# A change to a kernel

A Trainium2 kernel in raw Bass. Each change is traced through the code before it is run; then its result is given, and at the end why.

## The inputs

From the reference program:

~~~python
D_MODEL = 1024
BATCH = 1
SEQ = 256
DEPTH = 2
CHUNK = 64
N_A_LAYERS = DEPTH // 2
N_B_LAYERS = DEPTH - N_A_LAYERS
A_HEADS = 8
A_KEY_DIM = 128
A_VAL_DIM = D_MODEL // A_HEADS
A_FORGET_DIM = A_HEADS * A_KEY_DIM
A_IN_DIM = 2 * A_FORGET_DIM + 2 * D_MODEL
B_HEADS = 16
B_HEAD_DIM = D_MODEL // B_HEADS
B_DIM = B_HEADS * B_HEAD_DIM
B_PAST_CHUNKS = 8
B_BAND = (B_PAST_CHUNKS + 1) * CHUNK
REL_CLIP = 256
N_REL = REL_CLIP + CHUNK
FFN_DIM = -(-8 * D_MODEL // (3 * 256)) * 256
NORM_EPS = 1e-6
N_MOD = 6
MASK_VALUE = -1e30
MIN_FORGET = 1e-30
DEPTH_2 = 1
MEM_LEN = 256
EPS = 1e-6
HEAD_DIM = 64
ATTN_WIDTH = D_MODEL // 2
ATTN_Q_HEADS = ATTN_WIDTH // HEAD_DIM
ATTN_KV_HEADS = 2
ATTN_REP = ATTN_Q_HEADS // ATTN_KV_HEADS
KV_WIDTH = ATTN_KV_HEADS * HEAD_DIM
WINDOW = 128
ATTN_BLOCK = 128
SGU_WIDTH = D_MODEL - ATTN_WIDTH
SGU_GROUP_DIM = 64
SGU_GROUPS = SGU_WIDTH // SGU_GROUP_DIM
SGU_CHUNK = 128
IN_WIDTH = ATTN_WIDTH + 2 * KV_WIDTH + 2 * SGU_WIDTH
X_HEADS = 4
def setup_inputs(seed=0):
    out = dict(first_inputs(seed))
    for name, value in second_inputs(seed + 1).items():
        if name != "x":
            out[name + "_2"] = value
    return out
def setup_inputs(seed=0):
    import zlib
    import numpy as np
    out = dict(_drawn_inputs(seed))
    spreads = {}
    factors = {'norm_mix': 2.833,
     'a_out_norm': 3.177,
     'kv_norm': 8.0,
     'q_norm_2': 2.971,
     'attn_sinks_2': 3.686,
     'sgu_norm_2': 5.084,
     'norm_cross_2': 8.0,
     'norm_mem_2': 6.437,
     'cq_norm_2': 8.0,
     'ck_norm_2': 8.0,
     'norm_ffn_2': 8.0}
    for name, (base, spread) in spreads.items():
        noise = np.random.default_rng([zlib.crc32(name.encode()), seed]).standard_normal(out[name].shape)
        drawn = base * np.exp(spread * noise) if base else spread * noise
        out[name] = __import__('jax').numpy.asarray(drawn.astype(out[name].dtype))
    for name, factor in factors.items():
        out[name] = (out[name] * factor).astype(out[name].dtype)
    return out
~~~

## The kernel

This version passes the check below. Parts that the changes do not touch are left out, as marked.

~~~python
from contextlib import ExitStack
import concourse.bass as bass
from concourse import mybir
P = 128
ALU = mybir.AluOpType
ACT = mybir.ActivationFunctionType
F32 = mybir.dt.float32
F32R = mybir.dt.float32r
I32 = mybir.dt.int32
U8 = mybir.dt.uint8
AX = mybir.AxisListType.X
D = 1024
# ... lines 13 to 39 left out
    for name, rows in (("norm_mix", 16), ("norm_ffn", 16), ("a_lb", 8), ("kv_norm", 8), ("final_norm", 8),
                       ("norm_mix_2", 8), ("norm_cross_2", 8), ("norm_mem_2", 8), ("norm_ffn_2", 8),
                       ("a_out_norm", 1), ("out_norm_attn_2", 4), ("out_norm_sgu_2", 4), ("cq_norm_2", 2),
                       ("ck_norm_2", 2)):
        VEC[name] = at
        at += rows
    VEC["q_norm_2"], VEC["k_norm_2"] = at, at + 1
    return at + 2
ROWS2 = table2()
def plan():
    slots, pieces, jobs = [], [], {}
    turn = {"act": 0, "dve": 0}
    outs = []
    def slot(kind, matrix, at):
        slots.append({"kind": kind, "matrix": matrix, "at": at, "n": len(slots)})
        return slots[-1]
    def gemv(name, matrix, n):
        jobs[name] = [slot("gemv", matrix, 256 * i) for i in range(n)]
    def bank_of(p, engine, new):
        if new:
            outs.append(engine)
            turn[engine] += 1
        n = len(outs) - 1
        p["engine"], p["out"], p["turn"] = engine, n, turn[engine]
        p["engine_before"] = outs[n - 2] if n >= 2 else None
        p["turn_before"] = outs[:n - 1].count(outs[n - 2]) if n >= 2 else 0
        return p
    def extra(job, engine, n):
        jobs[job] = [bank_of({}, engine, True) for _ in range(n)]
    def piece(s, half, job, engine=None):
        p = {"w": len(pieces), "slot": s["n"], "half": half, "engine": engine}
        if engine:
            bank_of(p, engine, half == 0)
        s.setdefault("pieces", []).append(p["w"])
        pieces.append(p)
        jobs.setdefault(job, []).append(p)
        return p
    def linear(job, matrix, first, n, engine):
        for i in range(n):
            s = slot("lin", matrix, first + 256 * i)
            for half in range(2):
                piece(s, half, job, engine)
    stretch_slots = []
    def rows_slot():
        n, k = divmod(len(stretch_slots), DC)
        s = slot("rows", *(("mod0", 2048), ("modkv", 0), ("mod1", 0), ("mod1", 2048), ("mod1", 4096))[n])
        s["stretch"], s["k"], s["row_count"] = n, k, len(stretch_slots) + 1
        stretch_slots.append(s)
        return s
    def ffn(layer, with_gemv):
        for i in range(FFI + 1):
            if i < FFI:
                for part, engine in (("gate", "act"), ("up", "dve")):
                    s = slot("lin", f"ffn_in{layer}", 256 * i + (FFN if part == "up" else 0))
                    for half in range(2):
                        piece(s, half, f"{part}{layer}_{i}", engine)
            if i > 0:
                s = slot("out", f"ffn_out{layer}", 256 * (i - 1))
                for half in range(2):
                    piece(s, half, f"down{layer}_{i - 1}")
            if with_gemv:
                if i < FFI:
                    jobs[f"rows_ffn{i}"] = [rows_slot() for _ in range(3 if i < 2 else 2)]
    def rows_first(k):
        s = slot("rows_first", "mod0", 0)
        s["k"] = k
        return s
    jobs["rows_first"] = [rows_first(k) for k in range(DC - 1)]
    linear("zf", "a_in", D, 1, "act")
    jobs["rows_first"].append(rows_first(DC - 1))
    jobs["rows_a"] = []
# ... lines 111 to 120 stand in the diff
    ffn(0, True)
    jobs["rows_kv"] = []
    for i in range(12):
        job, matrix, first = (("kv_k", "kv", 0), ("kv_v", "kv", 0), ("b_q", "b_q", -2 * D))[i // 4]
        linear(job, matrix, first + 256 * i, 1, "act")
        if i in ROWS_AT:
            jobs["rows_kv"].append(rows_slot())
    linear("b_o", "b_o", 0, 4, "dve")
    ffn(1, False)
    linear("in2", "in2", 0, 7, "act")
    linear("ck", "ck", 0, 2, "act")
    extra("w_gate", "dve", 2)
    linear("ck", "ck", 512, 2, "act")
    linear("cv", "cv", 0, 2, "act")
    extra("w_half1", "act", 1)
    linear("cv", "cv", 512, 2, "act")
    extra("w_half0", "act", 1)
    linear("out2", "out2", 0, 4, "dve")
    linear("cq", "cq", 0, 4, "act")
    linear("co", "co", 0, 4, "dve")
    return slots, pieces, jobs
def two_blocks(nc, x, c, mod_w, mod_b, norm_mix, norm_ffn, ffn_w_in, ffn_w_out, a_w_in, a_w_out, a_lb,
               a_out_norm, kv_norm, kv_mod_w, kv_mod_b, kv_w, b_w_q, b_w_o, b_rel_bias, final_norm, mem_2,
               norm_mix_2, w_in_2, q_norm_2, k_norm_2, attn_sinks_2, sgu_norm_2, sgu_w_2, sgu_b_2,
               out_norm_attn_2, out_norm_sgu_2, w_out_2, norm_cross_2, norm_mem_2, w_cq_2, w_ck_2, w_cv_2,
               cq_norm_2, ck_norm_2, w_co_2, norm_ffn_2, w_router_group_2, w_router_expert_2, w1_2, w3_2,
               w2_2, out):
    slots, pieces, jobs = plan()
    matrices = {"mod0": mod_w[0], "mod1": mod_w[1], "modkv": kv_mod_w, "a_in": a_w_in[0], "a_out": a_w_out[0],
                "ffn_in0": ffn_w_in[0], "ffn_in1": ffn_w_in[1], "ffn_out0": ffn_w_out[0],
                "ffn_out1": ffn_w_out[1], "kv": kv_w, "b_q": b_w_q[0], "b_o": b_w_o[0], "in2": w_in_2,
                "out2": w_out_2, "ck": w_ck_2, "cv": w_cv_2, "cq": w_cq_2, "co": w_co_2}
    gemv_of = {}
    for s in slots:
        if s["kind"] == "gemv":
            gemv_of[s["n"]] = len(gemv_of)
    with ExitStack() as ctx:
        def sb(name, shape, dt=F32):
            return ctx.enter_context(nc.sbuf_tensor(name, shape, dt))
        def sem(name):
            return ctx.enter_context(nc.semaphore(name))
        ARENA = RING * SLOT + 19968
        arena = sb("arena", [P, ARENA])
        def part(at, *shape, base=RING * SLOT, rows=P):
            n = 1
            for k in shape:
                n *= k
            assert base + at + n <= ARENA
            flat = arena[0:rows, base + at:base + at + n]
            if len(shape) == 1:
                return flat
            names = "abcd"[:len(shape)]
            return flat.rearrange(f"p ({' '.join(names)}) -> p {' '.join(names)}",
                                  **{k: v for k, v in zip(names, shape)})
        ring = [arena[:, SLOT * n:SLOT * (n + 1)] for n in range(RING)]
        with ExitStack() as linear_only:
            wsplit = linear_only.enter_context(
                nc.sbuf_tensor("wsplit", [P, NBUF, 2, 1024], F32R))
            u = linear_only.enter_context(
                nc.sbuf_tensor("u", [P, 2, DC, T], F32R))
            hid = linear_only.enter_context(
                nc.sbuf_tensor("hid", [P, 2, 2, 2, T], F32R))
        late = sb("late", [P, RING * SLOT + DC * T])
        vec1 = sb("vec1", [P, 112])
        vec2 = sb("vec2", [P, ROWS2])
        ident = sb("ident", [P, P])
        ones = sb("ones", [P, P])
        mod = sb("mod", [P, 112])
        gain = sb("gain", [P, 5, DC])
        lbs = sb("lbs", [P, 4, HA])
        gsb = sb("gsb", [P, 2, 256])
# ... lines 192 to 474 left out
        def _(sp):
# ... lines 476 to 536 left out
        def _(pool):
# ... lines 538 to 606 left out
        def _(act):
# ... lines 608 to 626 left out
            def squares(name, src, written, job=None):
                for n, chunks in enumerate(CHUNKS):
                    if job and n < 4:
                        hi_upto(jobs[job][2 * n + 1]["w"] + LOOKAHEAD)
                    act.wait_ge(*written(n))
                    if n == 0:
                        for w in SQ_FREE[name]:
                            act.wait_ge(*w)
                    act.activation(sq[:, chunks, :], src[:, chunks, :], ACT.Square).then_inc(sq_done, 1)
                    if n == 0:
                        table_of(ACT.Sqrt)
            def added(job):
                return lambda n: ((h_first, ADDED[job]) if n == 3 else
                                  (lin_out["dve"], jobs[job][2 * min(n, 3)]["turn"]))
            def table_of(func):
                act.activation(stat[:, 48:49], ones[:, 0:1], func)
            def operand_hi(name, shift, after, order=range(DC)):
                i = OPERANDS[name]
                if after is not None:
                    act.wait_ge(piece_done, after + 1)
                for n, c_ in enumerate(order):
                    act.wait_ge(scaled, 8 * i + n + 1)
                    bias = shift(c_) if shift else 0.0
                    act.activation(u[:, 0, c_, :], sq[:, c_, :], ACT.Identity, bias=bias).then_inc(u_hi, 1)
            act.dma_start(c_row, c[0].rearrange("(r p) -> r p", p=P)).then_inc(ld_c, 16)
            for i, (row, n, src) in enumerate(((0, 48, mod_b[0]), (48, 16, kv_mod_b), (64, 48, mod_b[1]))):
                act.dma_start(rows1[row:row + n, :], src.rearrange("(r p) -> r p", p=P)).then_inc(ld_vec, 16)
            act.wait_ge(c_t, 1)
            act.wait_ge(const_done, 3)
            act.activation(cact[:, :, 7:8], ps[:, 1, 384:384 + DC].rearrange("p (c o) -> p c o", o=1),
                           ACT.Silu).then_inc(act_order, 1)
            for name, src in (("norm_mix", norm_mix.rearrange("l (r p) -> (l r) p", p=P)),
                              ("norm_ffn", norm_ffn.rearrange("l (r p) -> (l r) p", p=P)),
                              ("a_lb", a_lb[0].rearrange("(r p) -> r p", p=P)),
                              ("kv_norm", kv_norm.rearrange("(r p) -> r p", p=P)),
                              ("final_norm", final_norm.rearrange("(r p) -> r p", p=P)),
                              ("norm_mix_2", norm_mix_2.rearrange("(r p) -> r p", p=P)),
                              ("norm_cross_2", norm_cross_2.rearrange("(r p) -> r p", p=P)),
                              ("norm_mem_2", norm_mem_2.rearrange("(r p) -> r p", p=P)),
                              ("norm_ffn_2", norm_ffn_2.rearrange("(r p) -> r p", p=P)),
                              ("a_out_norm", a_out_norm),
                              ("out_norm_attn_2", out_norm_attn_2.rearrange("(r p) -> r p", p=P)),
                              ("out_norm_sgu_2", out_norm_sgu_2.rearrange("(r p) -> r p", p=P)),
                              ("cq_norm_2", cq_norm_2.rearrange("(r p) -> r p", p=P)),
                              ("ck_norm_2", ck_norm_2.rearrange("(r p) -> r p", p=P))):
                r0 = VEC[name]
                act.dma_start(rows2[r0:r0 + src.shape[0], :], src).then_inc(ld_vec, 16)
            for name, src in (("q_norm_2", q_norm_2), ("k_norm_2", k_norm_2)):
                r0 = VEC[name]
                for twice in range(2):
                    act.dma_start(rows2[r0:r0 + 1, 64 * twice:64 * twice + 64],
                                  src.rearrange("(r p) -> r p", r=1)).then_inc(ld_vec, 16)
            squares("mix0", h, lambda n: (setup_c, 1 + min(n, 3) // 2))
            root("mix0")
            act.wait_ge(setup_c, 5)
            act.activation(lbs[:, 3, :], lbs[:, 0, :], ACT.Exp).then_inc(act_order, 1)
            hi_upto(1)
            act.wait_ge(first_mm, DC)
            act.activation(gsb[:].rearrange("p a n -> p (a n)"), ps[:, 6, :], ACT.Copy).then_inc(rows_sb, 1)
            operand_hi("mix0", lambda c_: mod[:, c_:c_ + 1], None)
            for n, pair in enumerate(pairs("zf")):
                result(pair)
                act.activation(kd[:, 2 * n:2 * n + 2, :], bank(pair), ACT.Sigmoid).then_inc(lin_out["act"], 1)
            for n, pair in enumerate(pairs("q")):
                result(pair)
                act.activation(qA[:, 2 * n:2 * n + 2, :], bank(pair), ACT.Silu).then_inc(lin_out["act"], 1)
            for r in range(8):
                pair = jobs[("v" if r < 4 else "g") + str(r)]
                n = r % 4
                result(pair)
                if r < 4:
# ... lines 698 to 704 stand in the diff
                    gemv_rows(0)
            table_of(ACT.Sqrt)
            for b in range(2):
                act.wait_ge(a_mm, 4 * 8 + b + 1)
                act.activation(attA[:, 4 * b:4 * b + 4, 1, :],
                               ps[:, b, :].rearrange("p (h t) -> p h t", h=4), ACT.Copy).then_inc(a_x, 1)
            act.wait_ge(u_lo, 8)
            for n in range(4):
                act.wait_ge(a_o, 2 * n + 2)
                act.activation(sq[:, 2 * n:2 * n + 2, :], acc[:, 2 * n:2 * n + 2, :], ACT.Square).then_inc(a_sq, 1)
            act.wait_ge(a_var, 1)
            act.activation(stat[:, 16:32], stat[:, 0:16], ACT.Sqrt).then_inc(a_std, 1)
            for hh in range(HA):
                act.wait_ge(a_g, hh + 1)
                act.activation(u[:, 0, hh, :], sq[:, hh, :], ACT.Copy).then_inc(a_hi, 1)
            hi_upto(jobs["a_out"][0]["w"] + LOOKAHEAD)
            def ffn_act(layer, name, shift, before):
                squares(name, h, added(before), before)
                root(name)
                operand_hi(name, shift, LAST[before])
                for i in range(FFI):
                    fi = layer * FFI + i
                    pair = jobs[f"gate{layer}_{i}"]
                    result(pair)
                    if i >= 2:
                        wait_out(act, jobs[f"up{layer}_{i - 2}"][1])
                    act.activation(silu_g[:, i % 2, :, :], bank(pair), ACT.Silu).then_inc(lin_out["act"], 1)
                    for p in jobs[f"up{layer}_{i}"]:
                        hi_upto(p["w"] + LOOKAHEAD)
                    if i > 0:
                        for p in jobs[f"down{layer}_{i - 1}"]:
                            hi_upto(p["w"] + LOOKAHEAD - 1)
                    wait_out(act, jobs[f"up{layer}_{i}"][1])
                    if fi >= 2:
                        act.wait_ge(piece_done, jobs[f"down{(fi - 2) // FFI}_{(fi - 2) % FFI}"][1]["w"] + 1)
                    act.activation(hid[:, fi % 2, 0, :, :], hidden[:, i % 2, :, :], ACT.Copy).then_inc(f_hi, 1)
                    if layer == 0 and i in (4, 8):
                        act.wait_ge(rows_mm, 1 + i // 4)
                        act.activation(gsb[:].rearrange("p a n -> p (a n)"), ps[:, 7, :], ACT.Copy)\
                           .then_inc(rows_sb, 1)
                for p in jobs[f"down{layer}_{FFI - 1}"]:
                    hi_upto(p["w"] + LOOKAHEAD)
            ffn_act(0, "ffn0", lambda c_: mod[:, 24 + c_:25 + c_], "a_out")
            def attention_act(kind, hi_out, between=lambda i: None):
                first, n = FIRST[kind], COUNT[kind]
                r0, r1, every = runs(kind)
                def exps(i):
                    a = first + i
                    act.wait_ge(at_b, before_b(a + 1))
                    if i >= 2:
                        act.wait_ge(at_t, a - 1)
                    for m, r in enumerate((r0, r1)):
                        src = sc_sb[:, i % 2, r] if kind == "W" else ps[:, 2 + i % 2, r]
                        act.activation(pr_sb[:, i % 2, r], src, ACT.Exp,
                                       scale=q_rstd[:, 2 * i + m:2 * i + m + 1] if kind == "X" else 1.0,
                                       bias=small[:, 0, 2 * a + m:2 * a + m + 1],
                                       accum_out=small[:, 1, 2 * a + m:2 * a + m + 1]).then_inc(at_e, 1)
                def copy(i):
                    a = first + i
                    act.wait_ge(at_t, a + 1)
                    if i >= 2:
                        act.wait_ge(at_o, a - 1)
                    w = 128 * len(blocks(kind))
                    act.activation(pt_sb[:, i % 2, 0:w], ps[:, 4 + i % 2, 0:w], ACT.Copy).then_inc(at_pt, 1)
                def drain(i):
                    if drains(kind, i) is not None:
                        act.wait_ge(at_o, first + i + 1)
                        k, bank_ = o_bank(kind, i)
                        hi_out(i, bank_).then_inc(at_hi, 1)
                table_of(ACT.Exp)
                for i in range(n + 2):
# ... lines 776 to 952 left out
        def _(dve):
# ... lines 954 to 1003 left out
            def weighted_rows(s):
                k, total = s["k"], rows_sum[s["stretch"]]
                dve.wait_ge(slot_in[s["n"] % RING], slot_use(s["n"]))
                if k == 0:
                    dve.tensor_scalar(total, slot_dst(s), cact[:, k, 7:8], None, ALU.mult).then_inc(rows_done, 1)
                else:
                    dve.wait_ge(rows_done, s["row_count"] - 1)
                    dve.scalar_tensor_tensor(out=total, in0=slot_dst(s), scalar=cact[:, k, 7:8], in1=total,
                                             op0=ALU.mult, op1=ALU.add).then_inc(rows_done, 1)
            def add_gated(job, gate):
                for n, pair in enumerate(pairs(job)):
                    result(pair)
                    for m in range(2):
                        c_ = 2 * n + m
                        ins = dve.scalar_tensor_tensor(out=h[:, c_, :], in0=bank(pair)[:, m, :],
                                                       scalar=gate(c_) if gate else 1.0, in1=h[:, c_, :],
                                                       op0=ALU.mult, op1=ALU.add)
                        if n == 3 and m == 0:
                            ins.then_inc(h_first, 1)
                    ins.then_inc(lin_out["dve"], 1)
            dve.wait_ge(const_done, 6)
            si, ti, xi = (xor_i[:, n, :] for n in range(3))
            dve.tensor_tensor(xi.bitcast(I32), si.bitcast(I32), ti.bitcast(I32), ALU.bitwise_xor).then_inc(mask_made, 1)
            dve.tensor_tensor(si, ti.bitcast(I32), si.bitcast(I32), ALU.is_lt).then_inc(mask_made, 1)
            dve.wait_ge(mask_made, 2)
            dve.tensor_copy(ti, xi.bitcast(I32)).then_inc(mask_made, 1)
            dve.wait_ge(mask_made, 3)
            dve.scalar_tensor_tensor(out=xi, in0=si, scalar=1000.0, in1=ti, op0=ALU.mult, op1=ALU.add).then_inc(mask_made, 1)
            dve.wait_ge(mask_made, 4)
            dve.tensor_scalar(masks[:, 0, :], xi, 0.0, None, ALU.is_equal).then_inc(mask_made, 1)
            for n, H in enumerate(LEVELS):
                dve.wait_ge(mask_made, 5 + 2 * n)
                dve.tensor_scalar(ti, xi, float(H), None, ALU.is_ge).then_inc(mask_made, 1)
                dve.wait_ge(mask_made, 6 + 2 * n)
                dve.scalar_tensor_tensor(out=masks[:, n + 1, :], in0=xi, scalar=float(2 * H), in1=ti,
                                         op0=ALU.is_lt, op1=ALU.mult).then_inc(mask_made, 1)
            dve.tensor_reduce(out=fold[:], in_=ident[:].rearrange("p (g j) -> p j g", g=4)[:, 0:8, :], axis=AX,
                              op=ALU.add).then_inc(folded, 1)
            for b in range(2):
                dve.wait_ge(setup_t, 1 + b)
                dve.tensor_copy(h[:, 4 * b:4 * b + 4, :], acc[:, 4 * b:4 * b + 4, :]).then_inc(setup_c, 1)
            norm_rstd("mix0")
            dve.wait_ge(setup_t, 3)
            dve.tensor_copy(vec1[:], ps[:, 0, 0:112]).then_inc(setup_c, 1)
            dve.wait_ge(setup_t, 4)
            dve.tensor_copy(vec2[:], ps[:, 1, 0:ROWS2]).then_inc(setup_c, 1)
            lb_col = vec2[:, VEC["a_lb"]:VEC["a_lb"] + HA]
            dve.wait_ge(setup_c, 4)
            dve.tensor_tensor(lbs[:, 0, :], lb_col, lb_col, ALU.subtract).then_inc(setup_c, 1)
            dve.wait_ge(act_order, 2)
            dve.reciprocal(lbs[:, 1, :], lbs[:, 3, :]).then_inc(setup_c, 1)
            dve.wait_ge(setup_c, 6)
            dve.tensor_tensor(lbs[:, 2, :], lbs[:, 3, :], lbs[:, 1, :], ALU.mult).then_inc(setup_c, 1)
            dve.wait_ge(setup_c, 7)
            dve.tensor_tensor(lbs[:, 0, :], lbs[:, 2, :], lbs[:, 2, :], ALU.subtract).then_inc(setup_c, 1)
            dve.wait_ge(setup_c, 8)
            dve.tensor_scalar(lbs[:, 1, :], lbs[:, 0, :], -1.0, 1.0, ALU.mult, ALU.add).then_inc(setup_c, 1)
            dve.tensor_scalar(lbs[:, 2, :], lbs[:, 0, :], 1.0, -1.0, ALU.mult, ALU.add).then_inc(setup_c, 1)
            lo_upto(1)
            dve.wait_ge(gemv_col, 1)
            dve.tensor_tensor(mod[:, 0:16], modps[:, 0:16], vec1[:, 0:16], ALU.add).then_inc(mod_done, 1)
            dve.wait_ge(mod_done, 1)
            dve.scalar_tensor_tensor(out=gain[:, 0, :], in0=mod[:, 8:16], scalar=1.0,
                                     in1=vec2[:, VEC["norm_mix"]:VEC["norm_mix"] + DC],
                                     op0=ALU.add, op1=ALU.mult).then_inc(mod_done, 1)
            dve.wait_ge(mod_done, 2)
            operand("mix0", h, lambda c_: gain[:, 0, c_:c_ + 1], lambda c_: mod[:, c_:c_ + 1])
            for n, p in enumerate(jobs["zf"]):
                lo_upto(p["w"] + LOOKAHEAD)
                wait_out(dve, p)
                dve.tensor_scalar(FP[:, n, :], kd[:, n, :], lbs[:, 1, n:n + 1], lbs[:, 0, n:n + 1],
                                  ALU.mult, ALU.add).then_inc(a_prep, 1)
                dve.tensor_scalar(kA[:, n, :], kd[:, n, :], lbs[:, 2, n:n + 1], lbs[:, 1, n:n + 1],
                                  ALU.mult, ALU.add).then_inc(a_prep, 1)
                if n in (3, 5, 7):
                    weighted_rows(jobs["rows_a"][n // 2 - 1])
            dve.wait_ge(a_prep, 16)
# ... lines 1081 to 1089 stand in the diff
            def decayed(n):
                H = (LEVELS + [128])[n]
                if n > 0:
                    dve.wait_ge(a_mm, 4 * (n + 1))
                    dve.wait_ge(a_fg, 2 * n)
                dve.tensor_tensor(halves(qd, H, True), halves(qA, H, True), halves(FP, H, True), ALU.mult)\
                   .then_inc(a_dec, 1)
                dve.tensor_tensor(halves(kd, H, False), halves(kA, H, False), halves(GS, H, False), ALU.mult)\
                   .then_inc(a_dec, 1)
            def products(n):
                H = LEVELS[n]
                last = lambda upper: halves(FP, H, upper)[:, :, H - 1:H].to_broadcast([P, HA * T // (2 * H), H])
                dve.wait_ge(a_dec, 2 * n + 2)
                dve.tensor_tensor(halves(GS, H, False), halves(GS, H, False), last(True), ALU.mult)\
                   .then_inc(a_fg, 1)
                dve.wait_ge(a_fg, 2 * n + 1)
                dve.tensor_tensor(halves(FP, H, True), halves(FP, H, True), last(False), ALU.mult)\
                   .then_inc(a_fg, 1)
            def select(r):
                m = masks[:, r, :].rearrange("p (o t) -> p o t", o=1).to_broadcast([P, 4, P])
                for b in range(4):
                    dve.wait_ge(a_mm, 4 * r + b + 1)
                    dve.copy_predicated(out=attA[:, 2 * b:2 * b + 2, 0:3:2, :],
                                        mask=m.rearrange("p (h b) t -> p h b t", h=2),
                                        data=ps[:, 2 + b, :].rearrange("p (h b t) -> p h b t", h=2, b=2))\
                       .then_inc(a_cp, 1)
            decayed(0)
            products(0)
            for r in range(8):
                if r < 7:
                    for p in jobs[("v" if r < 4 else "g") + str(r)]:
                        lo_upto(p["w"] + LOOKAHEAD)
                select(r)
                if r < 7:
                    lo_upto(jobs[("v" if r + 1 < 4 else "g") + str(r + 1)][0]["w"] + LOOKAHEAD)
# ... lines 1125 to 1130 stand in the diff
            for n in range(4):
                two = slice(2 * n, 2 * n + 2)
                dve.wait_ge(a_sq, n + 1)
                dve.scalar_tensor_tensor(out=qA[:, two, :], in0=acc[:, two, :], scalar=vec("a_out_norm"),
                                         in1=gA[:, two, :], op0=ALU.mult, op1=ALU.mult).then_inc(a_t, 1)
            dve.wait_ge(a_ss, 1)
            dve.tensor_scalar(stat[:, 0:16], stps[:, 0:16], 1.0 / P, EPS, ALU.mult, ALU.add).then_inc(a_var, 1)
            dve.wait_ge(a_std, 1)
            dve.reciprocal(stat[:, 32:48], stat[:, 16:32]).then_inc(a_rs, 1)
            dve.wait_ge(a_t, 4)
            for n in range(HA + 2):
                if n < HA:
                    dve.wait_ge(a_bc, 2 * (n // 2) + 2)
                    dve.tensor_tensor(sq[:, n, :], qA[:, n, :], acc[:, n, :], ALU.mult).then_inc(a_g, 1)
                if n >= 2:
                    dve.wait_ge(a_hi, n - 1)
                    dve.tensor_tensor(u[:, 1, n - 2, :], sq[:, n - 2, :], u[:, 0, n - 2, :].bitcast(F32),
                                      ALU.subtract).then_inc(a_lo, 1)
            dve.wait_ge(gemv_col, 3)
            dve.tensor_tensor(mod[:, 16:48], modps[:, 16:48], vec1[:, 16:48], ALU.add).then_inc(mod_done, 1)
            dve.wait_ge(mod_done, 3)
            dve.scalar_tensor_tensor(out=gain[:, 1, :], in0=mod[:, 32:40], scalar=1.0,
                                     in1=vec2[:, VEC["norm_ffn"]:VEC["norm_ffn"] + DC],
                                     op0=ALU.add, op1=ALU.mult).then_inc(mod_done, 1)
            add_gated("a_out", lambda c_: mod[:, 16 + c_:17 + c_])
            def ffn_dve(layer, name, gains, shift, gate, between=lambda i: None):
                lo_upto(jobs[f"gate{layer}_0"][0]["w"] + LOOKAHEAD - 1)
                norm_rstd(name)
                operand(name, h, gains, shift)
                for i in range(FFI):
                    fi = layer * FFI + i
                    for p in jobs[f"gate{layer}_{i}"]:
                        lo_upto(p["w"] + LOOKAHEAD)
                    pair = jobs[f"up{layer}_{i}"]
                    result(pair)
                    wait_out(dve, jobs[f"gate{layer}_{i}"][0])
                    if fi >= 2:
                        dve.wait_ge(f_lo, fi - 1)
                    dve.tensor_tensor(hidden[:, i % 2, :, :], silu_g[:, i % 2, :, :], bank(pair),
                                      ALU.mult).then_inc(lin_out["dve"], 1)
                    if i > 0:
                        for p in jobs[f"down{layer}_{i - 1}"]:
                            lo_upto(p["w"] + LOOKAHEAD - 1)
                    between(i)
                    if layer == 0:
                        weighted_rows(jobs[f"rows_ffn{i}"][0])
                    dve.wait_ge(f_hi, fi + 1)
                    dve.tensor_tensor(hid[:, fi % 2, 1, :, :], hidden[:, i % 2, :, :],
                                      hid[:, fi % 2, 0, :, :].bitcast(F32), ALU.subtract).then_inc(f_lo, 1)
                    for s in jobs[f"rows_ffn{i}"][1:] if layer == 0 else ():
                        weighted_rows(s)
                lo_upto(LAST[f"down{layer}_{FFI - 1}"] + LOOKAHEAD - 1)
                for c_ in range(DC):
                    if c_ % 4 < 2:
                        dve.wait_ge(acc_bank, 2 * layer + c_ // 4 + 1)
                    else:
                        dve.wait_ge(piece_done, jobs[f"down{layer}_{FFI - 1}"][c_ // 4]["w"] + 1)
                    dve.scalar_tensor_tensor(out=h[:, c_, :], in0=acc[:, c_, :], scalar=gate(c_), in1=h[:, c_, :],
                                             op0=ALU.mult, op1=ALU.add).then_inc(acc_done, 1)
            def new_gains():
                dve.wait_ge(gemv_col, 5)
                dve.tensor_tensor(mod[:, 48:80], modps[:, 48:80], vec1[:, 48:80], ALU.add).then_inc(mod_done, 1)
                dve.wait_ge(mod_done, 5)
                for g, at, gain_of in ((2, 56, vec2[:, VEC["kv_norm"]:VEC["kv_norm"] + DC]),
                                       (3, 72, vec2[:, VEC["norm_mix"] + DC:VEC["norm_mix"] + 2 * DC])):
                    dve.scalar_tensor_tensor(out=gain[:, g, :], in0=mod[:, at:at + DC], scalar=1.0, in1=gain_of,
                                             op0=ALU.add, op1=ALU.mult).then_inc(mod_done, 1)
                dve.tensor_tensor(gain[:, 0, :], vec2[:, VEC["final_norm"]:VEC["final_norm"] + DC],
                                  vec2[:, VEC["norm_mix_2"]:VEC["norm_mix_2"] + DC], ALU.mult).then_inc(mod_done, 1)
                final = vec2[:, VEC["final_norm"]:VEC["final_norm"] + DC]
                dve.tensor_copy(weigh[:, :, 0], ones[:, 0:DC]).then_inc(mod_done, 1)
# ... lines 1202 to 1264 left out
            def splits(job):
                for n, p in enumerate(jobs[job]):
                    lo_upto(p["w"])
                    slot_no = ("kv_k", "kv_v", "b_q").index(job) * 4 + n // 2
                    if n % 2 == 1 and slot_no in ROWS_AT:
                        weighted_rows(jobs["rows_kv"][ROWS_AT.index(slot_no)])
# ... lines 1271 to 1517 left out
        def _(pe):
# ... lines 1519 to 1617 left out
                        mm.then_inc(sum_done, 1)
            def warm(pair, n):
                if pair[0]["engine_before"]:
                    pe.wait_ge(lin_out[pair[0]["engine_before"]], pair[0]["turn_before"])
                for _ in range(n):
                    pe.matmul(lin[pair[0]["out"] % 2][:, 0, :], ident[:], cact[:].rearrange("p k n -> p (k n)")[:, 0:T],
                              start=True, stop=True)
            def project(job, name, arriving, order=range(DC), follows=None):
                for n, pair in enumerate(pairs(job)):
                    if n == 0 and arriving:
                        linear_pair(pair, arriving, order)
                    else:
                        linear(pair[0], order=order)
                        linear(pair[1], order=order)
                    if n > 0:
                        sums(name, [n - 1])
                if follows:
                    warm(follows, 3)
                sums(name, [3])
                if follows:
                    warm(follows, 1)
            def spread(name):
                i = STATS[name]
                pe.wait_ge(rstd_done, i + 1)
                if i > 0:
                    pe.wait_ge(scaled, 8 * SCALED_BEFORE[name])
                for b in range(TB):
                    mm = pe.matmul(rbc[:, P * b:P * (b + 1)], stat[:, 4 + b:5 + b].to_broadcast([P, P]), ident[:],
                                   start=True, stop=True)
                mm.then_inc(bc_done, 1)
            pe.wait_ge(const_done, 4)
            pe.wait_ge(ld_c, 16)
            pe.transpose(ps[:, 1, 384:384 + DC], c_row, ident[0:DC, 0:DC]).then_inc(c_t, 1)
            pe.wait_ge(ld_x, 16)
            for c_ in range(DC):
                for b in range(TB):
                    mm = pe.transpose(acc[:, c_, P * b:P * (b + 1)], x_tok[:, b, P * c_:P * (c_ + 1)], ident[:])
                if c_ % 4 == 3:
                    mm.then_inc(setup_t, 1)
            pe.wait_ge(act_order, 1)
            first_rows(jobs["rows_first"][0:2])
            sums("mix0")
            first_rows(jobs["rows_first"][2:4])
            spread("mix0")
            first_rows(jobs["rows_first"][4:5])
            pe.wait_ge(ld_vec, 16 * 21)
            pe.transpose(ps[:, 0, 0:112], rows1[0:112, :], ident[0:112, 0:112]).then_inc(setup_t, 1)
            pe.transpose(ps[:, 1, 0:ROWS2], rows2[0:ROWS2, :], ident[0:ROWS2, 0:ROWS2]).then_inc(setup_t, 1)
            first_rows(jobs["rows_first"][5:7])
            pe.wait_ge(setup_c, 4)
            warm(jobs["zf"][0:2], 4)
            first_rows(jobs["rows_first"][7:8])
            warm(jobs["zf"][0:2], 2)
            columns(gsb[:].rearrange("p a n -> p (a n)"), 1, modps[:, 0:16]).then_inc(gemv_col, 1)
            warm(jobs["zf"][0:2], 3)
            linears(jobs["zf"] + jobs["q"], (u_lo, 0))
            def round_(r):
                q_, k_ = (qA, kA) if r == 0 else (qd, kd)
                if r == 0:
                    pe.wait_ge(a_prep, 17)
                    wait_out(pe, jobs["q"][-1])
                    pe.wait_ge(setup_c, 4)
                else:
                    pe.wait_ge(a_dec, 2 * r)
                for b in range(4):
                    if r > 0:
                        pe.wait_ge(a_cp, 4 * (r - 1) + b + 1)
                    for n in range(4):
                        hh, tb = 2 * b + n // 2, n % 2
                        mm = pe.matmul(ps[:, 2 + b, P * n:P * (n + 1)], k_[:, hh, P * tb:P * (tb + 1)],
                                       q_[:, hh, P * tb:P * (tb + 1)], start=True, stop=True)
# ... lines 1689 to 1695 stand in the diff
                    gemv(jobs[f"gemv_round{r}"])
                else:
# ... lines 1698 to 1704 stand in the diff
            column(0).then_inc(gemv_col, 1)
            pe.wait_ge(a_dec, 16)
            wait_out(pe, jobs["g7"][-1])
            for b in range(2):
                for n in range(4):
                    mm = pe.matmul(ps[:, b, P * n:P * (n + 1)], kd[:, 4 * b + n, 0:P], qd[:, 4 * b + n, P:T],
                                   start=True, stop=True)
                mm.then_inc(a_mm, 1)
            pe.wait_ge(a_x, 2)
            pe.wait_ge(a_cp, 32)
            for hh in range(HA):
                pe.matmul(acc[:, hh, :], vA[:, 0, P * hh:P * (hh + 1)], attA[:, hh, 0:2, :], start=True, stop=False)
                pe.matmul(acc[:, hh, P:T], vA[:, 1, P * hh:P * (hh + 1)], attA[:, hh, 2, :], start=False,
                          stop=True).then_inc(a_o, 1)
            for hh in range(HA):
                pe.wait_ge(a_sq, hh // 2 + 1)
                for b in range(TB):
                    mm = pe.matmul(stps[:, 2 * hh + b:2 * hh + b + 1], sq[:, hh, P * b:P * (b + 1)], ones[:, 0:1],
                                   start=True, stop=True)
            mm.then_inc(a_ss, 1)
            pe.wait_ge(a_rs, 1)
            for hh in range(HA):
                pe.wait_ge(a_t, hh // 2 + 1)
                for b in range(TB):
                    mm = pe.matmul(acc[:, hh, P * b:P * (b + 1)],
                                   stat[:, 32 + 2 * hh + b:33 + 2 * hh + b].to_broadcast([P, P]), ident[:],
                                   start=True, stop=True)
                mm.then_inc(a_bc, 1)
            project("a_out", "ffn0", (a_lo, 0), follows=jobs["gate0_0"])
            def ffn_pe(layer, name):
                spread(name)
                warm(jobs[f"gate{layer}_0"], 4)
                for i in range(FFI + 1):
                    if i < FFI:
                        if i == 0:
                            linears(jobs[f"gate{layer}_{i}"], (u_lo, 8 * OPERANDS[name]))
                        for p in jobs[f"up{layer}_{i}"] if i == 0 else jobs[f"gate{layer}_{i}"] + jobs[f"up{layer}_{i}"]:
                            linear(p)
                    if i > 0:
                        fi = layer * FFI + i - 1
                        pe.wait_ge(f_lo, fi + 1)
                        for p in jobs[f"down{layer}_{i - 1}"]:
                            pe.wait_ge(lo_done, p["w"] + 1)
                            for jj in range(4):
                                c_ = 4 * p["half"] + jj
                                for k in range(2):
                                    for n, (lo, x_) in enumerate(((0, 0), (0, 1), (1, 0))):
                                        mm = pe.matmul(acc[:, c_, :], piece_buf(p, lo)[:, k, P * jj:P * (jj + 1)],
                                                       hid[:, fi % 2, x_, k, :],
                                                       start=(i == 1 and c_ % 2 == 0 and k == 0 and n == 0),
                                                       stop=(i == FFI and k == 1 and n == 2),
                                                       skip_group_check=True)
                                if i == FFI and jj == 1:
                                    mm.then_inc(acc_bank, 1)
                            mm.then_inc(piece_done, 1)
                    if layer == 0 and i in (3, 7):
                        row_sums(1 + i // 4, ps[:, 7, :]).then_inc(rows_mm, 1)
                    elif layer == 0 and i in (4, 8):
                        pe.wait_ge(mod_done, 3)
                        columns(gsb[:].rearrange("p a n -> p (a n)"), 2 + i // 4,
                                modps[:, 32 + 4 * i:48 + 4 * i]).then_inc(gemv_col, 1)
            ffn_pe(0, "ffn0")
            def attention_pe(kind, keys, queries, values, chunks, bias=None, between=lambda i: None):
                first, n = FIRST[kind], COUNT[kind]
                def scores(i):
                    a = first + i
                    if i >= 2 and kind == "W":
                        pe.wait_ge(at_b, before_b(a - 1))
                    elif i >= 2:
                        pe.wait_ge(at_e, 2 * (a - 1))
                    o = ps[:, 2 + i % 2, :]
# ... lines 1776 to 2090 left out
def kernel(**inputs):
# ... lines 2092 to 2096 left out
    for name in _INPUTS:
        array = np.ascontiguousarray(inputs[name])
        arrays[f"in_{name}"] = array
        args.append(nc.dram_tensor(f"in_{name}", array.shape, mybir.dt.from_np(array.dtype),
# ... lines 2101 to 2105 left out
~~~

## The check

Each version is built for the chip and then run in the instruction-level simulator with its race detector on. The run must end, and the outputs must be finite and agree with the reference within bounds. A version can fail by a data race, a semaphore race, a deadlock, NaN or inf, wrong values, a read of memory that it has not written, or a refusal by the build. The simulator fills memory that was never written with NaN and refuses most reads of bytes that still belong to an earlier tile.

## Change 1, to the kernel above

~~~diff
--- before.py
+++ after.py
@@ -111,10 +111,13 @@
     for i in range(1, 8):
         job, first = (("zf", D), ("q", -D))[i // 4]
         linear(job, "a_in", first + 256 * i, 1, "act")
-        jobs["rows_a"] += [rows_slot() for _ in range(2 if i == 7 else 1)]
+        if i > 1:
+            jobs["rows_a"].append(rows_slot())
     for r in range(8):
         part, first = ("v", 2 * D) if r < 4 else ("g", 3 * D)
         linear(part + str(r), "a_in", first + 256 * (r % 4), 1, "act")
+        if r < 2:
+            jobs["rows_a"].append(rows_slot())
         gemv(f"gemv_round{r}", "mod0", 1)
         jobs[f"gemv_round{r}"][0]["at"] = 4 * D + 256 * r
     linear("a_out", "a_out", 0, 4, "dve")
@@ -698,7 +701,7 @@
                     act.activation(vA[:, :, 256 * n:256 * (n + 1)], bank(pair), ACT.Copy).then_inc(lin_out["act"], 1)
                 else:
                     act.activation(gA[:, 2 * n:2 * n + 2, :], bank(pair), ACT.Silu).then_inc(lin_out["act"], 1)
-                if r == 0:
+                if r == 2:
                     act.wait_ge(rows_mm, 1)
                     act.activation(gsb[:].rearrange("p a n -> p (a n)"), ps[:, 6, :], ACT.Copy).then_inc(rows_sb, 1)
                 elif r == 7:
@@ -1081,9 +1084,8 @@
             dve.tensor_scalar(FP, FP, MIN_FORGET, None, ALU.max).then_inc(a_prep, 1)
             for n, p in enumerate(jobs["q"]):
                 lo_upto(p["w"] + LOOKAHEAD)
-                if n % 2 == 1:
+                if n in (1, 3, 5):
                     weighted_rows(jobs["rows_a"][3 + n // 2])
-            weighted_rows(jobs["rows_a"][7])
             wait_out(dve, jobs["q"][-1])
             dve.wait_ge(a_prep, 17)
             dve.wait_ge(a_init, 3)
@@ -1125,6 +1127,8 @@
                     decayed(r + 1)
                     if r + 1 < 7:
                         products(r + 1)
+                    if r < 2:
+                        weighted_rows(jobs["rows_a"][6 + r])
             for p in jobs["g7"]:
                 lo_upto(p["w"] + LOOKAHEAD)
             wait_out(dve, jobs["g7"][-1])
@@ -1689,7 +1693,7 @@
                     mm.then_inc(a_mm, 1)
             for r in range(8):
                 pair = jobs[("v" if r < 4 else "g") + str(r)]
-                if r == 1:
+                if r == 3:
                     columns(gsb[:].rearrange("p a n -> p (a n)"), 2, modps[:, 16:32]).then_inc(gemv_col, 1)
                 if r < 4:
                     linear_tokens(pair)
@@ -1698,7 +1702,7 @@
                     linear(pair[0])
                     gemv(jobs[f"gemv_round{r}"])
                     linear(pair[1])
-                if r == 0:
+                if r == 2:
                     row_sums(0, ps[:, 6, :]).then_inc(rows_mm, 1)
                 round_(r)
             pe.wait_ge(folded, 1)
~~~

### Trace

1. The hunks, in the diff's order.
 - Plan: `rows_a` still gets eight entries. The old order was one per i=1..6 and two at i=7. The new order is one per i=2..7 (six), then one after each of `v0` and `v1`. Ring slots and load order move.
 - ACT: the copy of `ps[:, 6, :]` to `gsb`, behind `rows_mm` ≥ 1, moves from r=0 to r=2.
 - DVE, q loop: `rows_a[3..5]` stay; `[6]` and `[7]` leave.
 - DVE, round loop: `weighted_rows(rows_a[6 + r])` for r=0,1 is added after `decayed(r + 1)` and `products(r + 1)`.
 - PE: `columns(..., 2, modps[:, 16:32])` moves from r=1 to r=3.
 - PE: `row_sums(0, ps[:, 6, :])` moves from r=0 to r=2, still in front of `round_(r)`.

2. Are the eight rows of stretch 0 consistent? `rows_slot` computes `divmod(len(stretch_slots), DC)`. The eight entries of `rows_a` get n=0, k=0..7 and row_count 1..8. The following `ffn(0, True)` still starts at stretch 1. DVE calls entry 0 at zf n=3, 1 at n=5, 2 at n=7, 3, 4, 5 at q n=1, 3, 5, then 6 at r=0 and 7 at r=1. Each waits `rows_done` ≥ row_count−1, so the chain counts 0, 1, ..., 7 in program order. Arithmetic and order hold.

3. Can the early weighted rows starve on slots? At zf n=3 DVE needs entry 0, now behind zf2; before, it was behind zf1. At n=5 it needs entry 1 behind zf3, and at n=7 entry 2 behind q0. Each is a short distance beyond pieces whose splits are already requested. RING and LOOKAHEAD are in left-out lines, so the exact margin cannot be counted there.

4. Slot order near the rounds, numbering `v0` as 0: v0=0, rows_a[6]=1, gemv0=2, v1=3, rows_a[7]=4, gemv1=5, v2=6, gemv2=7, v3=8. Pieces are v0=16,17; v1=18,19; v2=20,21; v3=22,23. In DVE r=0, `lo_upto(v1[0]+LOOKAHEAD)` comes before rows_a[6] is consumed. With a lookahead of 3 that reaches piece 21, slot 6, which needs slot 6−RING free. RING=6 would need only slot 0, already split; RING=5 would need slot 1. The constant is not printed, so this gives no finding.

5. When does DVE reach rows_a[6]? In iteration r=0 it runs `select(0)` with `a_mm` ≥ 1..4, then `decayed(1)`, whose first line for n>0 is `dve.wait_ge(a_mm, 4 * (n + 1))`, so `a_mm` ≥ 8. `round_` increments `a_mm` once per b, four per round, so 8 means that `round_(1)` has finished. `round_(1)` needs `a_dec` ≥ 2, given by `decayed(0)`, and `a_cp` 1..4, given by `select(0)`. In PE r=1 nothing asks for the row sums now. `round_(1)` therefore completes, `products(1)` runs, and `weighted_rows(rows_a[6])` brings `rows_done` to 7.

6. When does DVE reach rows_a[7]? In iteration r=1, `select(1)` waits `a_mm` up to 8, which is met. Then `decayed(2)` waits `a_mm` ≥ 4·3 = 12 and `a_fg` ≥ 4. The value 12 is reached only by the fourth increment of `round_(2)`. Only after `decayed(2)` and `products(2)` is `weighted_rows(rows_a[7])` issued, bringing `rows_done` to 8.

7. What must PE do before `round_(2)`? Its body at r=2 is: `linear_tokens(pair)` and the gemv, then `if r == 2: row_sums(0, ps[:, 6, :]).then_inc(rows_mm, 1)`, then `round_(r)`. `row_sums(0)` reduces `rows_sum[0]`, the total that `weighted_rows` forms over k=0..7. Its body is left out. In the old kernel all eight DVE calls stood before the rounds, while PE ran on its own stream, so a wait on `rows_done` ≥ 8 was needed to order the read of the total after its last add. No other printed wait supplies that: at r=0 PE reaches `row_sums` before `round_(0)`, whose `a_prep` wait comes later.

8. Could another printed increment break the loop? `a_mm` is otherwise incremented only after all rounds, behind `a_dec` ≥ 16. `rows_done` is incremented in `weighted_rows`, and its eighth count for this stretch belongs to `rows_a[7]`. PE holds at `row_sums(0)` for count 8 with the value at 7. DVE holds at `decayed(2)` for `a_mm` 12 with the value at 8. Each count is issued only behind the other's wait. Timing cannot alter this: both are in-order instruction streams. If `row_sums` had no such wait, it would read a total before its last add, and in the passing version that read would have been unordered.

9. The other streams. ACT at r=2 has a wait for `rows_mm` ≥ 1, which PE never gives, so ACT stops as well, there at the latest. Had it gone on, `gsb` is written at r=2 and read by `columns` at r=3, the same one-round distance as before, with `rows_sb` unchanged in count. The earlier `gsb` contents were consumed by the first `columns` in front of zf. `ps[:, 6, :]` is bank 6; rounds use banks 2 to 5, so it does not overlap them. `modps[:, 16:32]` is still written before `gemv_col` is used for `mod[:, 16:48]`. These moves close.

10. Weighing. Slot margins depend on unseen constants and are only possible trouble. The cycle between `row_sums(0)` in front of `round_(2)` and `rows_a[7]` behind `decayed(2)` holds on every schedule, given the completion wait in `row_sums` that step 7 infers. The run is forecast to stop in round 2, with PE, DVE and ACT waiting for ever.

Verdict before the run: it deadlocks (chance of passing: 4 in 100).

### Result

The version deadlocked.

~~~text
DeadlockException: Deadlock detected!
simulate(): machine quiescent with 21 timeline(s) still parked — deadlock:
  Core 0: DVE waits for PE, PE waits for DVE.
  The program has branches, so an instruction said to be still to come may never run.
  Core 0: DVE is stuck at I-2573 (EventSemaphore, just before kernel.py:1097): a_mm (Sem150) is 8 and must be >= 12. PE I-5256 (Matmult, kernel.py:1691) would add 1, but comes 8 instructions after I-5247, where PE is stuck; 25 more instructions would add to it.
  Core 0: PE is stuck at I-5247 (Matmult, kernel.py:1600): rows_done (Sem118) is 7 and must be >= 8. DVE I-2582 (TensorScalarPtr, kernel.py:1014) would add 1, but comes 6 instructions after I-2573, where DVE is stuck; 32 more instructions would add to it.
  Core 0: PL is stuck at I-560 (DMACopy, kernel.py:555): a_lo (Sem163) is 0 and must be >= 8. DVE I-2710 (TensorTensor, kernel.py:1151) would add 1, but comes 76 instructions after I-2573, where DVE is stuck; 7 more instructions would add to it.
  Core 0: SP is stuck at I-112 (DMACopy, kernel.py:503): rows_done (Sem118) is 7 and must be >= 8. DVE I-2582 (TensorScalarPtr, kernel.py:1014) would add 1, but comes 6 instructions after I-2573, where DVE is stuck; 
~~~

## Trying a fix

Steps 6 to 8 found this: DVE holds `a_mm` at 8 of 12 in `decayed(2)`, PE holds `rows_done` at 7 of 8 in `row_sums(0)`. A repair must issue `rows_a[7]` before `decayed(2)`; moving the added call there keeps every PE and ACT placement.

~~~diff
--- before.py
+++ after.py
@@ -1125,9 +1125,9 @@
                 if r < 7:
                     lo_upto(jobs[("v" if r + 1 < 4 else "g") + str(r + 1)][0]["w"] + LOOKAHEAD)
+                    if r < 2:
+                        weighted_rows(jobs["rows_a"][6 + r])
                     decayed(r + 1)
                     if r + 1 < 7:
                         products(r + 1)
-                    if r < 2:
-                        weighted_rows(jobs["rows_a"][6 + r])
             for p in jobs["g7"]:
                 lo_upto(p["w"] + LOOKAHEAD)
~~~

At r=1 `rows_a[7]` now needs only what precedes `decayed(2)`: `select(1)`, served by `round_(1)`, and a slot that stands before `v2` in the plan. The stuck DVE had already passed the `lo_upto` for `v2`, so that load is likely in. `rows_done` reaches 8 and PE enters `round_(2)`. All counts stay. The remaining risk is a fault in later rounds or in the moved `columns`, hidden so far by the deadlock. Chance of passing: 87 in 100.

The patched version passed the check.

The patched version passed, so the cycle is gone; later rounds and the moved `columns` hold too, in the simulator, as it was not run on a chip. That the load is in rested on left-out lines. The patch cures the fault. "A repair must issue" is false: `row_sums(0)` behind `round_(2)` would also break the cycle. Both weighted rows now precede `decayed(r + 1)`; moving `rows_a[6]` was not needed for this cycle.

## Why change 1 failed

The rule comes from the code: `decayed(n)` for n > 0 opens with a wait for `round_(n)`, so work placed behind it in DVE's stream cannot feed anything that PE needs before the end of that round. The kernel before the change was safe because DVE issued all eight weighted rows before its round loop.

A chip would hang too: the in-order streams wait on semaphores that never reach their counts, which the Trainium skill's "Debugging Trainium Hangs" lists as an unsatisfiable set of waits.

The trace in hindsight. The forecast of a deadlock was right, and steps 6 to 8 decided it. Step 2 is false in "Each waits `rows_done` ≥ row_count−1": the k == 0 branch has no `rows_done` wait, so only seven of the eight wait.

Step 7 inferred the `rows_done` wait inside `row_sums` from left-out lines; the message confirms a PE wait for 8. The slot margins in steps 3 and 4 rested on the unprinted RING and LOOKAHEAD; the patched version passed with the plan's slot order unchanged, so they did not stop it. Step 8 gives no count of later `a_mm` increments, but one made from the code agrees with the message: rounds 2 to 7 give 24 increments and the two later products give 2, one plus "25 more".

To carry over. When work that feeds a cross-engine reduction is spread into a round loop, find every wait that precedes its last part in the producer's stream, and check that the consumer does not stand ahead of the work that satisfies any of these waits.
